# A change to a kernel

A Trainium2 kernel in Tile. Each change is traced through the code before it is run; then its result is given, and at the end why.

## The inputs

From the reference program:

~~~python
D_MODEL = 1024
BATCH = 1
SEQ = 256
DEPTH = 2
N_NSA_HEADS = 8
N_NSA_KV = 2
NSA_GROUP = N_NSA_HEADS // N_NSA_KV
N_SB_HEADS = 4
N_FOX_HEADS = 4
HEAD_DIM = D_MODEL // (N_NSA_HEADS + N_SB_HEADS + N_FOX_HEADS)
MIX_WIDTH = (N_NSA_HEADS + N_SB_HEADS + N_FOX_HEADS) * HEAD_DIM
ROPE_DIM = HEAD_DIM // 4
ROPE_THETA = 500000.0
CMP_BLOCK = 32
CMP_STRIDE = 16
CMP_HIDDEN = HEAD_DIM
SEL_BLOCK = 64
SEL_TOPK = 16
WINDOW = 512
Q_BLOCK = 128
SEL_Q_BLOCK = 32
MEM_LEN = 256
N_MEM_HEADS = 4
MEM_HEAD_DIM = 64
D_FF = 2816
CONV_WIDTH = 3
EPS = 1e-6
NSA_Q = N_NSA_HEADS * HEAD_DIM
NSA_KV = N_NSA_KV * HEAD_DIM
NSA_GATES = 3 * N_NSA_HEADS
SB_W = N_SB_HEADS * HEAD_DIM
FOX_W = N_FOX_HEADS * HEAD_DIM
IN_COLS = NSA_Q + 6 * NSA_KV + NSA_GATES + 3 * SB_W + 3 * FOX_W + N_FOX_HEADS
GRID_W = 64
CTX_LEN = 256
N_MOD = 6
DN_QK_HEADS = 8
DN_V_HEADS = 16
DN_HEAD_DIM = 128
DN_REP = DN_V_HEADS // DN_QK_HEADS
DN_KEY_W = DN_QK_HEADS * DN_HEAD_DIM
DN_CONV = 5
DN_CHUNK = 64
def setup_inputs(seed=0):
    out = dict(first_inputs(seed))
    for name, value in second_inputs(seed + 1).items():
        if name != "x":
            out[name + "_2"] = value
    return out
def setup_inputs(seed=0):
    import zlib
    import numpy as np
    out = dict(_drawn_inputs(seed))
    spreads = {}
    factors = {'norm_mix': 2.997,
     'b_forget': 3.286,
     'cmp_pe_k': 8.0,
     'norm_cross': 8.0,
     'norm_mem': 7.036,
     'conv_b': 4.113,
     'norm1_g_2': 6.154,
     'norm2_g_2': 35.747,
     'final_g_2': 7.392,
     'dn_norm_g_2': 8.0,
     'att_qn_g_2': 8.0,
     'att_kn_g_2': 8.0}
    for name, (base, spread) in spreads.items():
        noise = np.random.default_rng([zlib.crc32(name.encode()), seed]).standard_normal(out[name].shape)
        drawn = base * np.exp(spread * noise) if base else spread * noise
        out[name] = jnp.asarray(drawn.astype(out[name].dtype))
    for name, factor in factors.items():
        out[name] = (out[name] * factor).astype(out[name].dtype)
    return out
~~~

## The kernel

This version passes the check below. Parts that the changes do not touch are left out, as marked.

~~~python
import copy
import numpy as np
import concourse.bass as bass
import concourse.bacc as _bacc
import concourse.tile as tile
from concourse import mybir
from concourse._compat import with_exitstack
from concourse.bass_utils import run_bass_kernel_spmd
F32 = mybir.dt.float32
F32R = mybir.dt.float32r
I32 = mybir.dt.int32
U32 = mybir.dt.uint32
# ... lines 13 to 15 left out
PSUM = bass.MemoryType.PSUM
DRAM = bass.MemoryType.DRAM
D = 1024
S = 256
# ... lines 20 to 44 left out
def make_consts():
# ... lines 46 to 60 left out
    half = 8
# ... lines 62 to 64 left out
    for tt in range(2):
        sl = slice(tt * 128, tt * 128 + 128)
# ... lines 67 to 85 left out
    row, col = (t // 64).astype(f), (t % 64).astype(f)
# ... lines 87 to 89 left out
    for tt in range(2):
        sl = slice(tt * 128, tt * 128 + 128)
# ... lines 92 to 95 left out
    for nm, c in (("cst0", base), ("cst1", c1), ("cst2", c2), ("cst3", c3), ("cst4", c4)):
        o, parts = 0, []
# ... lines 98 to 106 left out
        self.parts, self.offs, self.n = [], {}, 0
# ... lines 108 to 114 left out
def first_layout(a):
# ... lines 116 to 148 left out
    for i in range(2):
        w2.append(np.concatenate([a["cmp_wk2"][i], a["cmp_wk2"][i], a["cmp_wv2"][i]], 1))
# ... lines 151 to 196 left out
    E.beside, E.due, E.rate, E.paced = steps, 0, rate, paced
# ... lines 198 to 207 left out
def weave(main, fill, a, b, E=None):
    t = 0
    for _ in main:
        t += a
        while t >= b:
            t -= b
            if E is None or E.last is None:
                next(fill, None)
            else:
                with E.tc.issue_after(E.last):
                    next(fill, None)
def drain(*gens):
    for g in gens:
        for _ in g:
# ... lines 222 to 225 left out
def setup(ctx, tc, aps, voffs):
    E = Env()
    E.nc, E.tc, E.a, E.voffs = tc.nc, tc, aps, voffs
    E.ctx = ctx
    nc = tc.nc
    E.cp = ctx.enter_context(tc.tile_pool(name="const", bufs=1))
    E.wp = E.ps = E.nb = E.wu = None
    E.sp = SPL
    E.cst, E.xps = {}, {}
    E.beside, E.due, E.rate, E.last, E.paced, E.first = None, 0, 0, None, 0, None
    load_const(E, E.cp, "cst0")
    E.ones = E.cp.tile([128, 128], F32, name="ones")
    nc.vector.memset(E.ones, 1.0)
    E.mhalf = E.cp.tile([128, 16], F32, name="mhalf")
    nc.gpsimd.memset(E.mhalf, -0.5)
    E.ident = C(E, "ident")
    E.vec = {}
    E.evn = 0
# ... lines 244 to 247 left out
    E.cst[name] = t
# ... lines 249 to 257 left out
    E.vec[pk] = t
def wtile(E, ap, off, kt, width):
    out = []
    per = max(1, E.wu // width)
# ... lines 262 to 272 left out
class psum:
    def __init__(self, E, name, **tags):
        self.E, self.tags, self.c = E, tags, E.tc.tile_pool(name=name + "ps", bufs=1, space=PSUM)
    def __enter__(self):
        self.old = self.E.ps, self.E.nb
        self.E.ps, self.E.nb = self.c.__enter__(), self.tags
    def __exit__(self, *e):
        self.c.__exit__(*e)
        self.E.ps, self.E.nb = self.old
class phase:
    def __init__(self, E, name, wb, side=None, wu=1024, **tags):
        self.wu = wu
        self.E, self.tags, self.name, self.wb, self.side = E, tags, name, wb, side
    def __enter__(self):
        E = self.E
        self.old = (E.ps, E.wp, E.nb, E.wu)
        self.c1 = E.tc.tile_pool(name=self.name + "ps", bufs=1, space=PSUM, side=self.side)
        self.c2 = E.tc.tile_pool(name=self.name + "wt", bufs=self.wb, side=self.side)
        E.wp, E.wu = self.c2.__enter__(), self.wu
        if self.tags:
            E.ps, E.nb = self.c1.__enter__(), self.tags
    def __exit__(self, *e):
        E = self.E
# ... lines 296 to 298 left out
        E.ps, E.wp, E.nb, E.wu = self.old
def bank(E, tag, name):
    ps, n = E.xps.get(tag) or (E.ps, E.nb[tag])
    return ps.tile([128, 512], F32, name=name, tag=tag, bufs=n)
def acc(E, name="acc"):
    return bank(E, "acc" if "acc" in E.nb else "ps", name)
def pst(E, name="ps"):
    return bank(E, "ps" if "ps" in E.nb else "S", name)
def acc2(E):
    return [acc(E), bank(E, "o" if "o" in E.nb else "acc", "acc")]
def mm(E, out, lhsT, rhs, start, stop):
    return E.nc.tensor.matmul(out, lhsT=lhsT, rhs=rhs, start=start, stop=stop)
def evac(E, out, in_):
    E.evn += 1
    if E.evn % 2:
        E.nc.scalar.copy(out, in_)
    else:
        E.nc.vector.tensor_copy(out, in_)
# ... lines 317 to 324 left out
def rstd(E, pool, x, n, w, name):
    nc = E.nc
    ss = pool.tile([128, n], F32, name=name + "ss", tag="ss")
    for t in range(n):
        dve = t % 2 and w == D
        sq = pool.tile([128, w], F32, name=name + "sq", **(dict(tag="xn", bufs=2) if dve else dict(tag="sq")))
# ... lines 331 to 336 left out
def norm_T(E, pool, x, gain, name, shift=None, tag=None, side=None):
    hT = pool.tile([128, 8, 256], F32, name=name, tag=tag or "hT")
    with E.tc.tile_pool(name=name + "n", bufs=1, side=side) as tmp:
        norm_T_(E, tmp, x, gain, name, shift, hT)
    return hT
def norm_T_(E, pool, x, gain, name, shift, hT):
# ... lines 343 to 345 left out
    for t in range(2):
# ... lines 347 to 351 left out
        xn.append(y)
    for c in range(8):
        if c % 2 == 0:
            p = pst(E)
# ... lines 356 to 382 left out
def lin_cols_(E, hT, ap, off, nt, fn):
    for t in range(nt):
        w = wtile(E, ap, off + t * D * 128, 8, 128)
        o = acc(E)[:, 0:256]
# ... lines 387 to 393 left out
def split(E, P, src, i):
# ... lines 395 to 397 left out
    l = P.tile([128, 512], F32R, name="sl", tag="l")[:, :n]
# ... lines 399 to 401 left out
    else:
        nc.scalar.copy(h, src)
    eng = nc.vector if lo else nc.gpsimd
    E.pin = eng.tensor_tensor(out=l, in0=src, in1=h.bitcast(F32), op=ALU.subtract).ins
    return h, l
def split_x(E, P, hT, name, xs=None, nb=0):
# ... lines 408 to 411 left out
    for k in range(n):
# ... lines 413 to 415 left out
        else:
            nc.scalar.copy(hi, hT[:, k])
# ... lines 418 to 423 left out
def lin_rows_split(E, P, xs, w, width, fn):
    p = [acc(E) for _ in range(2)]
# ... lines 426 to 437 left out
def lin_cols_split(E, P, xs, ap, off, nt, fn, tag="acc", nb=0, xf=None):
    nc = E.nc
    k0 = 4 if xf is not None else 0
    for t in range(nt):
        p = bank(E, tag, "acs")
# ... lines 443 to 457 left out
        if nb:
            s = P.tile([128, 256], F32, name="ssum", tag="s", bufs=2)
            nc.scalar.copy(s[:, nb:256], p[:, 256:512 - nb])
            nc.scalar.copy(s[:, 0:nb], p[:, 512 - nb:512])
# ... lines 462 to 465 left out
def softmax_pairs(E, pool, jobs, causal, scale):
# ... lines 467 to 470 left out
    def products(job):
        S_ = [bank(E, "S", "S"), bank(E, "S", "S")]
# ... lines 473 to 478 left out
    for ji, job in enumerate(jobs):
# ... lines 480 to 483 left out
        for g in range(2):
# ... lines 485 to 515 left out
            t = bank(E, "pt", "PTp")
# ... lines 517 to 519 left out
            nc.scalar.copy(pt[:, :n], t[:, :n])
# ... lines 521 to 535 left out
def cross_kv(E, PK, PM, i, memT_d):
# ... lines 537 to 543 left out
    lin_cols(E, mT, a["w_mk"], i * D * 256, 2, lambda t, p: evac(E, kmT[:, t], p))
    w = wtile(E, a["w_mv"], i * D * 256, 8, 256)
    lin_rows(E, mT, w, 256, lambda tt, p: evac(E, vm[:, tt], p))
    return kmT, vm
def first_layer(E, i, x, memT_d):
# ... lines 549 to 553 left out
    with tc.tile_pool(name=f"fl{i}", bufs=1) as P1:
# ... lines 555 to 570 left out
        def f1(tt, p):
            nc.vector.tensor_copy(qk[:, tt, 512:896], p[:, :384])
            for g in range(2):
                nc.scalar.copy(dup[:, tt, 2 + g],
                               p[:, 384 + g * 64:448 + g * 64][:, None, :].to_broadcast([128, 2, 64]))
        def f2(tt, p):
            evac(E, vr[:, tt, :512], p)
        def f3(tt, p):
            evac(E, vr[:, tt, 512:768], p[:, :256])
            nc.vector.tensor_copy(gl[:, tt], p[:, 256:284])
        w1, w2 = [], []
        for kv in range(2):
            t = E.wp.tile([128, 1024], F32, name=f"cw1{kv}", tag="w")
            nc.scalar.dma_start(t, a["cw1"][i * 2 + kv])
            w1.append(t)
# ... lines 586 to 604 left out
        for b in range(0, 6, 2):
            p = pst(E)
# ... lines 607 to 611 left out
            evac(E, qkT[:, b:b + 2].rearrange("p a b -> p (a b)"), p)
        kd = PQ.tile([128, 4, 256], F32, name="kd")
        for b in range(2):
            p = pst(E)
# ... lines 616 to 621 left out
            nc.scalar.copy(kd[64:128, 2 * b:2 * b + 2, 0:255], pv[64:128, :, 1:256])
        kb = PQ.tile([128, 2, 16, 30], F32, name="kb")
        hid_ps = acc(E, "hid")
# ... lines 625 to 639 left out
        p = pst(E)
# ... lines 641 to 652 left out
        pT = pst(E)
        for tt in range(2):
            p = pst(E)
# ... lines 656 to 672 left out
        evac(E, ptc, pT[:120, 0:256])
        class Nsa(Job):
# ... lines 675 to 677 left out
            def begin(self):
                j = self.j
                if self.br == 0:
                    Nsa.o[j] = o = bank(E, "o", "o")[:, :256]
# ... lines 682 to 692 left out
            def end(self):
                if self.br == 1:
                    evac(E, oT[:, self.j], Nsa.o[self.j])
        softmax_pairs(E, WK, [Nsa(j, br) for j in range(4) for br in range(2)], True, 1.0)
# ... lines 697 to 713 left out
        p = pst(E)
# ... lines 715 to 720 left out
        p2 = pst(E)
# ... lines 722 to 724 left out
        T, L, Z = [], [], []
        for hh in range(4):
            pr, g = hh // 2, hh % 2
            z = bank(E, "S", "Z")
# ... lines 729 to 736 left out
            nc.scalar.copy(at, z[:, :384])
            T.append(t1)
            Z.append(at)
# ... lines 740 to 743 left out
        for hh in range(4):
# ... lines 745 to 750 left out
            zi = bank(E, "S", "Zi")
# ... lines 752 to 754 left out
            zs.append(zi)
        for hh in range(4):
# ... lines 757 to 763 left out
            if g == 0:
                o = bank(E, "o", "o")[:, :256]
            pv_mm(E, o[g * 64:g * 64 + 64], lambda kb: vr[:, kb, 256 + hh * 64:320 + hh * 64], at, True, True, True)
            tick(E, 5)
            if g:
                evac(E, oT[:, 4 + pr], o)
        class Fox(Job):
            def __init__(self, pr):
                self.pr = pr
            def begin(self):
                self.o = bank(E, "o", "o")[:, :256]
# ... lines 775 to 785 left out
            def end(self):
                evac(E, oT[:, 6 + self.pr], self.o)
        softmax_pairs(E, WK, [Fox(pr) for pr in range(2)], True, 1.0)
# ... lines 789 to 797 left out
    with tc.tile_pool(name=f"fc{i}", bufs=1) as P1, tc.tile_pool(name=f"fcw{i}", bufs=2) as WK:
        hT = norm_T(E, P1, x, vec(f"norm_cross{i}"), "hcr")
        qT = P1.tile([128, 2, 256], F32, name="qT")
        lin_cols(E, hT, a["w_mq"], i * D * 256, 2, lambda t, p: evac(E, qT[:, t], p))
        oT = P1.tile([128, 2, 256], F32, name="oTc")
        class Cross(Job):
            def __init__(self, pr):
                self.pr = pr
            def begin(self):
                self.o = bank(E, "o", "o")[:, :256]
# ... lines 808 to 813 left out
            def end(self):
                evac(E, oT[:, self.pr], self.o)
        softmax_pairs(E, WK, [Cross(pr) for pr in range(2)], False, 0.125)
# ... lines 817 to 823 left out
    with tc.tile_pool(name=f"ff{i}", bufs=1) as P1, tc.tile_pool(name=f"ffw{i}", bufs=3) as WK, \
            tc.tile_pool(name=f"ffs{i}", bufs=FB) as PU:
        hT = norm_T(E, P1, x, vec(f"norm_ffn{i}"), "hff")
        xs = split_x(E, P1, hT, "xs")
        cw = [vec(f"conv_w{i}_{t}") for t in range(3)]
        cb = vec(f"conv_b{i}")
        aT = P1.tile([128, 2, 22, 256], F32R, name="aT")
        for t in range(22):
            cv = []
            def conv(half, o):
                ct = t + 22 * half
                u = WK.tile([128, 256], F32, name="cv", tag=f"cv{half}")
# ... lines 836 to 840 left out
                cv.append(u)
# ... lines 842 to 845 left out
            nc.scalar.copy(aT[:, 0, t], cv[0])
            nc.vector.tensor_tensor(out=aT[:, 1, t], in0=cv[0], in1=aT[:, 0, t].bitcast(F32), op=ALU.subtract)
        for n in range(2):
# ... lines 849 to 861 left out
            for tt in range(2):
                sl = x[tt][:, n * 512:n * 512 + 512]
                nc.vector.tensor_tensor(out=sl, in0=sl, in1=y[tt], op=ALU.add)
def bcast_row(E, pool, ap, n, name):
    t = pool.tile([128, n], F32, name=name)
    E.nc.scalar.dma_start(t, bass.AP(tensor=ap.tensor, offset=ap.offset, ap=[[0, 128], [1, n]]))
# ... lines 868 to 873 left out
def load_rows(E, pool, ap, name):
    x = []
    for t in range(2):
        xt = pool.tile([128, D], F32, name=f"{name}{t}")
        E.nc.scalar.dma_start(xt, ap[t * 128:t * 128 + 128])
        x.append(xt)
    return x
def first_block(E, pool, dram):
    nc, tc, a = E.nc, E.tc, E.a
    x = load_rows(E, pool, a["x"], "x")
    with tc.tile_pool(name="fb", bufs=1) as PB:
# ... lines 885 to 888 left out
        with tc.tile_pool(name="mem", bufs=1) as PM:
            memT = PM.tile([128, 8, 256], F32, name="memT")
            m = []
            for t in range(2):
                mt = PM.tile([128, D], F32, name=f"m{t}")
                nc.scalar.dma_start(mt, a["mem"][t * 128:t * 128 + 128])
                m.append(mt)
# ... lines 896 to 898 left out
            for c in range(0, 8, 2):
                p = pst(E)
# ... lines 901 to 904 left out
                evac(E, memT[:, c:c + 2].rearrange("p a b -> p (a b)"), p)
# ... lines 906 to 908 left out
        with tc.tile_pool(name="ffn", bufs=1) as PF:
# ... lines 910 to 912 left out
    return E.cp.tile([128, 48, 2], F32, name=f"ada{i}")
def ada(E, i, t, chunks, side=None):
    nc = E.nc
    b = V(E, "vec2", f"ab{i}")
    with E.tc.tile_pool(name=f"ada{i}{chunks[0]}", bufs=1, side=side) as P:
        for c in chunks:
            w = wtile(E, E.a["ada_w"], i * D * 6144 + c * D * 512, 8, 512)
            p = acc(E)
# ... lines 921 to 924 left out
            nc.scalar.copy(r, p[:, 0:128])
            q = pst(E)
# ... lines 927 to 931 left out
def ada_gain(E, t, par, st, g, name):
    nc = E.nc
    o = E.cp.tile([128, 8], F32, name=name)
    nc.vector.scalar_tensor_tensor(out=o, in0=t[:, (par + 1) * 8:(par + 2) * 8, st], scalar=1.0, in1=g,
                                   op0=ALU.add, op1=ALU.mult)
    sh = E.cp.tile([128, 8], F32, name=name + "s")
    nc.vector.tensor_copy(sh, t[:, par * 8:par * 8 + 8, st])
    return o, sh
def ada_row(E, pool, t, par, st, name):
    row = pool.tile([128, D], F32, name=name)
    for h in range(2):
        p = pst(E)
        for c in range(4):
            col = t[:, par * 8 + h * 4 + c, st:st + 1]
            mm(E, p[:, c * 128:c * 128 + 128], col.to_broadcast([128, 128]), E.ident, True, True)
        evac(E, row[:, h * 512:h * 512 + 512], p)
    return row
CH_TILE = (0, 1, 1, 0)
POS = (0, 2, 3, 1)
def dn_gates(E, P1, hT, side=None):
    nc, tc, a = E.nc, E.tc, E.a
    vec = lambda n: V(E, "vec2", n)
    G_ = Env()
    for n in ("beta", "nbeta", "bdec", "neG", "eGs", "g", "G"):
        setattr(G_, n, P1.tile([128, 4, 16], F32, name=n))
    G_.egl = P1.tile([128, 4, 2, 16], F32, name="egl")
    beta, g, G = G_.beta, G_.g, G_.G
    with tc.tile_pool(name="dng", bufs=1, side=side) as PA:
# ... lines 960 to 969 stand in the diff
            for half in range(2):
                dr = (half + s // 2) % 2
                sl = slice(half * 64, half * 64 + 64)
                o = CH_TILE[s] * 64 + dr * 32
                nc.vector.tensor_copy(beta[sl, s], p[sl, o:o + 16])
                nc.vector.tensor_copy(gr[sl, s], p[sl, o + 16:o + 32])
        nc.scalar.activation(beta, beta, AF.Sigmoid)
        nc.vector.tensor_scalar(G_.nbeta, beta, -1.0, None, op0=ALU.mult)
        dtb = vec("dtb").rearrange("p (s h) -> p s h", s=2)
        al = PA.tile([128, 2, 16], F32, name="al")
# ... lines 980 to 990 left out
        p = pst(E)
# ... lines 992 to 1004 left out
        for s in range(4):
            for half in range(2):
                dr = (half + s // 2) % 2
                o = 192 + half * 64 + s * 16
                nc.scalar.activation(G_.egl[:, s, dr], p[:, o:o + 16], AF.Exp)
# ... lines 1010 to 1013 left out
class banks:
    def __init__(self, E, name, side, **tags):
        self.E, self.name, self.side, self.tags = E, name, side, tags
    def __enter__(self):
        E = self.E
        self.c = E.tc.tile_pool(name=self.name, bufs=1, space=PSUM, side=self.side)
        ps = self.c.__enter__()
        E.xps = {t: (ps, n) for t, n in self.tags.items()}
    def __exit__(self, *e):
        self.c.__exit__(*e)
        self.E.xps = {}
def deltanet(E, x, A, B, gate, St_d, fresh, nm, side=None, late=None):
    nc, tc = E.nc, E.tc
    with tc.tile_pool(name=nm + "p", bufs=1, side=side) as P1:
        load_const(E, P1, "cst2")
        hT = norm_T(E, P1, x, A, "hdn", shift=B, side=side)
        with tc.tile_pool(name=nm + "s", bufs=1, side=side) as PS, tc.tile_pool(name=nm + "w", bufs=2, side=side) as WK, \
                tc.tile_pool(name=nm + "g", bufs=2, side=side) as PG, \
                tc.tile_pool(name=nm + "d", bufs=1, space=DRAM) as PD:
            dn_groups(E, P1, x, gate, St_d, fresh, hT, PG, PS, WK, PD, side, late)
def dn_groups(E, P1, x, gate, St_d, fresh, hT, PG, PS, WK, PD, side, late):
# ... lines 1035 to 1037 left out
    def proj(gi, res):
        kq = PG.tile([128, 4, 4, 2, 64], F32, name="kq")
        krow = PG.tile([128, 2, 4, 128], F32, name="krow")
        vrow = PG.tile([128, 2, 8, 128], F32, name="vrow")
        res.extend((kq, krow, vrow))
# ... lines 1043 to 1045 left out
    def proj_(parts, kq, krow, vrow):
        for kind, cidx in parts:
            st = {}
            def fconv(t, p):
                ct = cidx * 4 + t
# ... lines 1051 to 1055 left out
                                                   in1=u[:, os], op0=ALU.mult, op1=ALU.add)
                xs = WK.tile([128, 256], F32, name="cvs")
                uv = u.rearrange("p (c t) -> p c t", c=4)
                xv = xs.rearrange("p (c t) -> p c t", c=4)
                nc.scalar.activation(xv[:, 0:2], uv[:, 0::3], AF.Silu)
                nc.scalar.activation(xv[:, 2:4], uv[:, 1:3], AF.Silu)
                if kind >= 2:
                    pt = pst(E)
                    nc.tensor.transpose(pt[:, 0:128], xs[:, 0:128], E.ident)
                    nc.tensor.transpose(pt[:, 128:256], xs[:, 128:256], E.ident)
                    evac(E, vrow[:, :, (kind - 2) * 4 + t], pt[:, 0:256].rearrange("p (a d) -> p a d", a=2))
                    return
                for ti in range(2):
                    if t == 0:
                        st[ti] = pst(E) if cidx % 2 else bank(E, ("kq", "tx", "su", "ps")[2 * kind + ti], "st")
                    nc.tensor.transpose(st[ti][:, t * 128:t * 128 + 128], xs[:, ti * 128:ti * 128 + 128], E.ident)
                if t < 3:
                    return
                ss = WK.tile([128, 2, 4], F32, name="cvr")
                for ti in range(2):
                    for j in range(4):
                        sq = WK.tile([128, 128], F32, name="cvq")
                        nc.scalar.activation(sq, st[ti][:, j * 128:j * 128 + 128], AF.Square,
                                             accum_out=ss[:, ti, j:j + 1])
                ss = rsqrt(E, WK, ss, 1.0, "l2")
                if kind == 0:
                    nc.vector.tensor_scalar(ss, ss, 128.0 ** -0.5, None, op0=ALU.mult)
                s0 = 1 - kind
                for ti in range(2):
                    rows = krow[:, ti] if kind else WK.tile([128, 4, 128], F32, name="qrow", bufs=1)
                    nc.vector.tensor_tensor(out=rows, in0=st[ti].rearrange("p (j d) -> p j d", j=4),
                                            in1=ss[:, ti, :, None].to_broadcast([128, 4, 128]), op=ALU.mult)
                    pt = pst(E)
# ... lines 1089 to 1091 left out
                    nc.scalar.copy(kq[:, :, 2 * ti, s0], pv[:, :, 0])
                    nc.vector.tensor_copy(kq[:, :, 2 * ti + 1, 1 - s0], pv[:, :, 1])
            yield from lin_cols_(E, hT, a["dn_w_in"], cidx * D * 512, 4, fconv)
    def decay(gi, res):
# ... lines 1096 to 1098 left out
        for s in range(4):
            sg = s // 2
            U = C(E, f"U{sg}")
            p = pst(E)
            for hh in range(8):
                h = gi * 8 + hh
                for half in range(2):
                    sl = slice(half * 64, half * 64 + 64)
                    mm(E, p[sl, hh * 64:hh * 64 + 64], G_.g[sl, s, h:h + 1].to_broadcast([64, 64]),
                       U[sl, half * 64:half * 64 + 64], True, True)
# ... lines 1109 to 1113 left out
        for sg in range(2):
            sl = slice(2 * sg, 2 * sg + 2)
            nc.scalar.activation(N[:, sl], N[:, sl], AF.Exp)
# ... lines 1117 to 1120 left out
    def mats(gi, kq, res):
# ... lines 1122 to 1125 left out
        hs = slice(gi * 8, gi * 8 + 8)
        for ti, (cl, ch) in enumerate(((0, 1), (2, 3))):
            p = pst(E)
            for h in range(4):
                o = h * 128
                mm(E, p[0:64, o:o + 128], kq[:, h, cl, 0], kq[:, h, cl].rearrange("p a t -> p (a t)"), True, True)
                mm(E, p[64:128, o:o + 64], kq[:, h, ch, 1], kq[:, h, ch, 1], True, True)
                mm(E, p[64:128, o + 64:o + 128], kq[:, h, ch, 1], kq[:, h, ch, 0], True, True)
            evac(E, kk[:, ti].rearrange("p h n -> p (h n)"), p)
# ... lines 1135 to 1138 left out
        for s in range(4):
            ti, sg = CH_TILE[s], s // 2
            kv = kk[:, ti]
# ... lines 1142 to 1144 left out
            nc.vector.tensor_tensor(out=N[:, s], in0=N[:, s],
                                    in1=G_.nbeta[:, s, hs, None].to_broadcast([128, 8, 64]), op=ALU.mult)
# ... lines 1147 to 1172 left out
        T = Nm
# ... lines 1174 to 1177 left out
        nc.scalar.dma_start(mf(dT)[0:64], Tf[0:64])
        nc.scalar.dma_start(mf(dT)[64:128], Rf[64:128])
        Tc = PS.tile([128, 4, 8, 32], F32, name="Tc", bufs=1)
        for s in range(4):
            for half in range(2):
                dr = (half + s // 2) % 2
                for b in range(2):
                    r0 = half * 64 + b * 32
                    nc.sync.dma_start(Rc[r0:r0 + 32, s, :, b * 32:b * 32 + 32],
                                      dR[dr, s, :, b].rearrange("h j i -> j h i"))
                    if b == dr:
# ... lines 1189 to 1212 stand in the diff
        St = PS.tile([128, 2, 8, 128], F32, name="St")
        std = St_d.rearrange("p (d h e) -> p d h e", d=2, h=16)[:, :, gi * 8:gi * 8 + 8]
        if not fresh:
            nc.sync.dma_start(St, std)
        for s in range(4):
            ti, sg = CH_TILE[s], s // 2
            zero = fresh and s == 0
            last = s == 3 and not fresh
            for qh in range(4):
                tick(E, 4)
                yield
                hs = slice(2 * qh, 2 * qh + 2)
                gh = slice(gi * 8 + 2 * qh, gi * 8 + 2 * qh + 2)
                ov = ob[:, ti, hs]
                X = vrow[:, ti, hs]
                if not zero:
# ... lines 1229 to 1236 stand in the diff
                            mm(E, o[r:r + 64].rearrange("p h e -> p (h e)"), kq[:, qh, POS[c], sl],
                               St[:, dr, hs].rearrange("p h e -> p (h e)"), True, True)
                    for e in range(2):
                        h = gi * 8 + 2 * qh + e
                        nc.vector.scalar_tensor_tensor(out=X[:, e], in0=kx[:, e], scalar=G_.neG[:, s, h:h + 1],
                                                       in1=vrow[:, ti, 2 * qh + e], op0=ALU.mult, op1=ALU.add)
                    qs = ov if sg == 0 else WK.tile([128, 2, 128], F32, name="qs")
                    for e in range(2):
                        h = gi * 8 + 2 * qh + e
                        nc.scalar.mul(qs[:, e], qx[:, e], G_.eGs[:, s, h:h + 1])
                    if sg:
                        nc.gpsimd.tensor_tensor(out=ov, in0=ov, in1=qs, op=ALU.add)
                pb = bank(E, "tx", "tx")
                pv, po = (pb[:, j * 256:j * 256 + 256].rearrange("p (h e) -> p h e", h=2) for j in range(2))
                for e in range(2):
                    for half in range(2):
                        r = half * 64
                        mm(E, pv[r:r + 64, e], Rc[r:r + 64, s, 2 * qh + e], X[r:r + 64, e], True, True)
                vn = WK.tile([128, 2, 128], F32, name="vn")
                for e in range(2):
                    nc.scalar.mul(vn[:, e], pv[:, e], G_.beta[:, s, gi * 8 + 2 * qh + e:gi * 8 + 2 * qh + e + 1])
                if not last:
                    vd = WK.tile([128, 2, 128], F32, name="vd")
                    nc.vector.tensor_tensor(out=vd, in0=pv, in1=G_.bdec[:, s, gh, None].to_broadcast([128, 2, 128]),
                                            op=ALU.mult)
                for e in range(2):
                    for half in range(2):
                        r, ro = half * 64, (1 - half) * 64
                        mm(E, po[ro:ro + 64, e], qkT[r:r + 64, s, 2 * qh + e], vn[r:r + 64, e], True, True)
                if zero:
                    nc.scalar.copy(ov, po)
                else:
# ... lines 1269 to 1287 stand in the diff
        sz = PS.tile([128, 8, 256], F32, name="sz")
        res.append(sz)
        for hg in range(2):
            yield from lin_cols_(E, hT, a["dn_w_in"], (8 + gi * 2 + hg) * D * 512, 4,
                     lambda t, p: nc.scalar.activation(sz[:, hg * 4 + t], p, AF.Silu))
    def zproj2(res, xo, wo):
        sz = PS.tile([128, 8, 256], F32, name="sz")
        res.append(sz)
        for k in range(0, 8, 4):
            x2, src = xo[k // 4], hT[:, k:k + 4]
            nc.scalar.copy(x2[:, :, 0:256], src)
            nc.gpsimd.tensor_tensor(out=x2[:, :, 256:512], in0=src, in1=x2[:, :, 0:256].bitcast(F32), op=ALU.subtract)
        for t in range(8):
# ... lines 1301 to 1303 left out
            nc.scalar.copy(h, w)
            nc.gpsimd.tensor_tensor(out=l, in0=w, in1=h.bitcast(F32), op=ALU.subtract)
            p = acc(E)[:, 0:256]
# ... lines 1307 to 1313 left out
    def output(gi, ob, sz, xo, ws_):
        ob, sz = ob[0], sz[0]
        for hg in range(2):
            for tt in range(2):
                o = ob[:, tt, hg * 4:hg * 4 + 4]
                r = rstd(E, WK, [o[:, e] for e in range(4)], 4, 128, "on")
                pt = pst(E)
# ... lines 1321 to 1324 left out
                for j, c in enumerate(((3, 0), (2, 1))[tt]):
                    sl = (slice(None), slice(hg * 4, hg * 4 + 4), slice(c * 64, c * 64 + 64))
                    nc.vector.scalar_tensor_tensor(out=sz[sl], in0=pv[:, :, j * 64:j * 64 + 64], scalar=vec("dng"),
                                                   in1=sz[sl], op0=ALU.mult, op1=ALU.mult)
                if tt:
                    src = sz[:, hg * 4:hg * 4 + 4]
                    x2 = PG.tile([128, 4, 512], F32R, name="xo", tag=("vrow", "qkT")[hg])
                    xo.append(x2)
                    nc.scalar.copy(x2[:, :, 0:256], src)
# ... lines 1334 to 1336 left out
        for n in range(2):
            w = wtile(E, a["dn_w_out"], (n * 2 + gi) * D * 512, 8, 512)
            def fo(tt, p):
                y = WK.tile([128, 512], F32, name="yo", bufs=1)
                nc.vector.tensor_tensor(out=y, in0=p, in1=g1[:, n * 512:n * 512 + 512], op=ALU.mult)
                sl = x[tt][:, n * 512:n * 512 + 512]
                nc.vector.tensor_tensor(out=sl, in0=sl, in1=y, op=ALU.add)
            if n == 0:
                wo = [PG.tile([128, 2, 2, 512], F32R, name="wo", tag=t) for t in (("kq", "Rc", "kq", "Rc") if gi else ("kq", "Rc"))]
# ... lines 1346 to 1348 left out
            for k in range(8):
                if k % 2 == 0:
                    ws = wo[(n * 4 + k // 2) % len(wo)]
                    for j in range(2):
                        nc.scalar.copy(ws[:, 0, j], w[k + j])
# ... lines 1354 to 1367 left out
    da, db, pa, pb, za, zb, oa, ob, g1, xo, wo = ([] for _ in range(11))
# ... lines 1369 to 1372 left out
    E.first = None
# ... lines 1374 to 1391 left out
def peer_route(E, P, PI, WK, i, lin, done):
# ... lines 1393 to 1412 left out
    for cidx in range(4):
        q = PI.tile([128, 4, 256], F32, name="pq", bufs=2)
        lin(a["peer_wq"], i * D * 2048 + cidx * D * 512, 4, lambda t, p: evac(E, q[:, t], p))
        for tt in range(2):
            p = pst(E)
            for t in range(4):
                mm(E, p[:, t * 128:t * 128 + 128], q[:, t, tt * 128:tt * 128 + 128], skT[:, cidx * 4 + t], True, True)
            nc.scalar.copy(sc[tt][:, cidx * 4:cidx * 4 + 4].rearrange("p a b -> p (a b)"), p)
        drain(top(0, range(cidx * 4, cidx * 4 + 4)))
    yield
    for tt in range(2):
# ... lines 1424 to 1442 left out
        for c in range(2):
# ... lines 1444 to 1463 left out
            idf.append(r)
# ... lines 1465 to 1477 left out
def peer_prep(E, x, A, B, h_d, ix_d, gt_d, ixT):
    nc, tc = E.nc, E.tc
    def done(t, idx, gate, idf):
        nc.sync.dma_start(ix_d[t * 128:t * 128 + 128], idx)
        nc.sync.dma_start(gt_d[t * 128:t * 128 + 128], gate.rearrange("p h a -> p (h a)"))
        if t == 0:
            xf = WK.tile([128, 128], F32, name="xf")
            nc.vector.tensor_copy(xf, idx)
            p = pst(E)
            nc.tensor.transpose(p[:, 0:128], xf, E.ident)
            nc.vector.tensor_copy(ixT, p[:, 0:128])
    with phase(E, "pq", 1, side="right", acc=1, ps=1), tc.tile_pool(name="cp", bufs=1, side="right") as P, \
            tc.tile_pool(name="pcw", bufs=2, side="right") as WK:
        with phase(E, "pqw", 4, side="right"), tc.tile_pool(name="cpi", bufs=1, side="right") as PI:
            hT = norm_T(E, PI, x, A, "hp", shift=B, side="right")
            for t in range(2):
                for c in range(0, 8, 4):
                    p = pst(E)
# ... lines 1496 to 1498 left out
                    evac(E, h, p)
# ... lines 1500 to 1530 left out
def gather_sum_pe(E, P, R, s, ixT, co_d, y_d):
# ... lines 1532 to 1534 left out
    p = bank(E, "gy", "gy")
    nc.tensor.transpose(p[:, 0:16], cr, E.ident[0:16, 0:16])
    nc.scalar.copy(cT, p[:, 0:16])
    for t in range(0, 16, 4):
        gs = []
        for j in range(4):
# ... lines 1541 to 1544 left out
            gs.append(g)
            if j < 3:
                yield
        for n in range(2):
            p = bank(E, "gy", "gy")
# ... lines 1550 to 1552 left out
            nc.scalar.copy(gs[0][:, n * 512:n * 512 + 512], p)
        nc.sync.dma_start(y_d[s * 16 + t:s * 16 + t + 4], gs[0][0:128:32])
        yield
class Few:
    def __init__(self, E, P, R, nb, h_d, D_):
        self.E, self.P, self.R, self.n, self.nb, self.h_d = E, P, R, nb // 16, nb, h_d
# ... lines 1559 to 1571 left out
        self.E.nc.gpsimd.indirect_dma_start(out=g, out_offset=None, in_=self.E.a[tab],
                                            in_offset=bass.IndirectOffsetOnAxis(ap=self.ix[:, s, k:k + 1], axis=0))
        return g
    def steps(self, z):
# ... lines 1576 to 1588 left out
        for s in range(self.n):
            y = self.P.tile([128, D], F32, name=f"fy{s}")
            yield from gather_sum(self.E, self.R, self.ix[:, s], self.c[:, s], y)
            self.y.append(y)
    def finish(self, WK, x, g2):
        E, nc, nb = self.E, self.E.nc, self.nb
        p = bank(E, "gp", "yf")[:, 0:8 * nb].rearrange("p (c t) -> p c t", c=8)
# ... lines 1596 to 1600 left out
        for n in range(2):
            cs = slice(n * 512, n * 512 + 512)
            p = bank(E, "gp", "yT")[0:nb]
# ... lines 1604 to 1606 left out
class Dense:
    def __init__(self, E, P, i, x, few):
        self.E, self.i, self.few = E, i, few
# ... lines 1610 to 1612 left out
        self.left, self.at = 128, {}
        self.sl = P.tile([128, 4, 256], F32, name="sl")
        self.iota = P.tile([128, 128], F32, name="iota")
        E.nc.gpsimd.iota(self.iota, pattern=[[1, 128]], base=0, channel_multiplier=0,
                         allow_small_or_imprecise_dtypes=True)
    def prep(self, P, PU, nm):
        E, nc, tc = self.E, self.E.nc, self.E.tc
        with tc.tile_pool(name=nm + "w", bufs=2) as WK:
            fl = lambda t: t.rearrange("p h a -> p (h a)")
            lin = lambda *z: lin_cols_split(E, PU, self.xs, *z, tag="y", nb=self.nb, xf=self.xf)
            def done(t, idx, gate, idf):
                if t == 0 and self.few:
                    self.few.route(idx, gate)
                p = pst(E)
                for j, src in enumerate((idf[0], idf[1], gate)):
                    nc.tensor.transpose(p[:, j * 128:j * 128 + 128], fl(src), E.ident)
                nc.scalar.copy(self.sl[:, 0:3, t * 128:t * 128 + 128], p[:, 0:384].rearrange("p (j t) -> p j t", j=3))
                nc.scalar.mul(self.sl[:, 3, t * 128:t * 128 + 128], p[:, 256:384], -1.0)
# ... lines 1631 to 1633 left out
    def up(self, c, PU, n):
        E, nc, a = self.E, self.E.nc, self.E.a
        T, o1 = self.T, 2 * self.T
        p = bank(E, "y", "au")
        us = []
        for o in (4, 0):
            ut = E.wp.tile([128, 512], F32, name="ut", tag="w")
            nc.sync.dma_start(ut, a["peer_ut"][self.i, c, :, o:o + 4].rearrange("p k e -> p (k e)"))
            us.append(ut)
# ... lines 1643 to 1656 left out
        if self.nb:
            nc.scalar.copy(cf, p[:, T:o1])
# ... lines 1659 to 1668 left out
    def spread(self, WK, t, n):
        E, nc = self.E, self.E.nc
# ... lines 1671 to 1673 left out
        col = lambda j, k: self.sl[:, j, t + k:t + k + 1]
# ... lines 1675 to 1678 left out
        nc.vector.tensor_tensor(out=R, in0=self.iota[:, None, :].to_broadcast([128, 4, 128]),
                                in1=self.sl[:, 0, t:t + 4, None].to_broadcast([128, 4, 128]), op=ALU.is_equal)
        p = bank(E, "gp", "gp")
# ... lines 1682 to 1685 left out
        for h in range(2):
# ... lines 1687 to 1691 left out
            if m < 64:
                nc.scalar.copy(g[:, :, m:64], ph[:, :, m:64])
# ... lines 1694 to 1705 left out
    def down(self, PV, n, cs):
        E, nc, a = self.E, self.E.nc, self.E.a
        T = self.T
        first, last = self.left == 128, self.left == len(cs)
        if first:
            self.y = [bank(E, "y", "y")[:, 0:2 * T] for _ in range(4)]
        self.left = self.left - len(cs) or 128
        for c in cs:
# ... lines 1714 to 1718 left out
            end = last and c == cs[-1]
            if c % FD == FD - 1:
                for k in range(4):
                    mm(E, self.y[k][:, 0:T], vt[:, k * 128:k * 128 + 128], g, False, end)
                continue
            gs = PV.tile([128, 2, T], F32R, name="gs", bufs=4)
            nc.scalar.copy(gs[:, 0], g)
# ... lines 1726 to 1731 left out
    def finish(self, P, n, x, g2):
        E, nc, nb, T = self.E, self.E.nc, self.nb, self.T
# ... lines 1734 to 1742 left out
        for t in (1, 0):
            p = bank(E, "gp", "yT")
# ... lines 1745 to 1747 left out
def peer_in(E, x, A, B, nm, nb, h_d):
    Pc = E.tc.tile_pool(name=nm + "s", bufs=1, side="right")
    P = Pc.__enter__()
    with psum(E, nm + "q", ps=4), E.tc.tile_pool(name=nm + "l", bufs=1) as PL:
        hT = norm_T(E, P, x, A, "hp", shift=B)
        xs = split_x(E, P, hT[:, 4:8], "xs", nb=nb)
        if nb:
            h = PL.tile([nb, 8, 128], F32, name="hrow")
            for c in range(0, 8, 4):
                p = pst(E)
                for j in range(4):
                    E.nc.tensor.transpose(p[0:nb, j * 128:j * 128 + 128], hT[:, c + j, 0:nb], E.ident)
                evac(E, h[:, c:c + 4].rearrange("p c d -> p (c d)"), p[0:nb])
            E.nc.sync.dma_start(h_d[0:nb], h.rearrange("p c d -> p (c d)"))
    return Pc, (hT, xs)
def lat_peer(E, i, Pc, xf, g2, nm, out, h_d=None, beside=None, mid=None):
    nc, tc = E.nc, E.tc
    nb = NB[i]
    T = 256 - nb
    with psum(E, nm, **DPS), tc.tile_pool(name=nm + "x", bufs=1) as PW, \
            tc.tile_pool(name=nm + "b", bufs=GB) as PB, tc.tile_pool(name=nm + "d", bufs=1, space=DRAM) as PD:
# ... lines 1769 to 1771 left out
        M = Dense(E, PW, i, xf, few)
        with tc.tile_pool(name=nm + "G", bufs=1) as PG:
            M.G = [PG.tile([128, 64, T], F32, name="G0")]
            with tc.tile_pool(name=nm + "r", bufs=1) as P:
# ... lines 1776 to 1782 left out
            if beside is not None:
                wait(M.sl[:, 0, 255:256])
# ... lines 1785 to 1788 left out
            with tc.tile_pool(name=nm + "H", bufs=1) as PH:
                M.G.append(PH.tile([128, 64, T], F32, name="G1"))
                drain(ups)
                with tc.tile_pool(name=nm + "k", bufs=2) as WK:
# ... lines 1793 to 1826 left out
DPS = dict(acc=1, ps=1, gp=2, y=4)
# ... lines 1828 to 1833 left out
    two = lambda t: t.rearrange("p (d two) -> p d two", two=2)
# ... lines 1835 to 1838 left out
def head_norm(E, WK, src, nh, dst):
# ... lines 1840 to 1842 left out
    for tt in range(2):
        r = WK.tile([128, nh, 128], F32, name="hrw", bufs=2)
        nc.scalar.copy(r.rearrange("p h d -> p (h d)"), src[tt])
# ... lines 1846 to 1848 left out
        rows.append(r)
# ... lines 1850 to 1866 left out
def heads_T(E, y, nh, dst):
    pt = pst(E)
    for h in range(nh):
        E.nc.tensor.transpose(pt[:, h * 128:h * 128 + 128], y[:, h], E.ident)
    evac(E, dst, pt[:, :nh * 128].rearrange("p (h t) -> p h t", h=nh))
def ctx_keys(E, PK, g2, A, B, xc_d, yc_d, kn):
# ... lines 1873 to 1875 left out
    with tc.tile_pool(name="ck", bufs=1) as P1, phase(E, "ckp", 4):
        with tc.tile_pool(name="cx", bufs=1) as PX:
# ... lines 1878 to 1885 left out
        p = [bank(E, "gp", "kv") for _ in range(2)]
# ... lines 1887 to 1889 left out
        for tt in range(2):
            evac(E, v[:, tt], p[tt][:, 256:512])
# ... lines 1892 to 1898 left out
def attention(E, xl, A, B, g1, kc, vc):
    nc, tc, a = E.nc, E.tc, E.a
    with tc.tile_pool(name="atp", bufs=1) as P, tc.tile_pool(name="atw", bufs=2) as WK, \
            tc.tile_pool(name="ats", bufs=4) as PU:
# ... lines 1903 to 1906 left out
        with tc.tile_pool(name="ath", bufs=1) as PH:
            hT = norm_T(E, PH, xl, A, "hat", shift=B)
            split_x(E, P, hT, "xs", xs)
        def rows(n, nh, gcs, dst):
            w = wtile(E, a["att_w_in"], n * D * 512, 8, 512)
            p = []
            lin_rows_split(E, PU, xs, w, 512, lambda tt, q: p.append(q))
            if n == 2:
                for tt in range(2):
                    evac(E, v[:, tt], p[tt][:, 256:512])
# ... lines 1917 to 1924 left out
        def logits(h):
            S_ = []
            for tt in range(2):
                s = bank(E, "S", "S")
# ... lines 1929 to 1931 left out
                S_.append(s)
            return S_
        nxt = logits(0)
        for h in range(8):
# ... lines 1936 to 1940 left out
            for tt in range(2):
# ... lines 1942 to 1950 left out
                t = pst(E)
                for kb in range(4):
                    nc.tensor.transpose(t[:, kb * 128:kb * 128 + 128], p[:, kb * 128:kb * 128 + 128], E.ident)
                evac(E, pt[:, :, tt * 128:tt * 128 + 128], t.rearrange("p (k q) -> p k q", k=4))
            o = acc(E, "o")[:, 0:256]
            for kb in range(4):
                mm(E, o, (vc, v)[kb // 2][:, kb % 2, g * 128:g * 128 + 128], pt[:, kb], kb == 0, kb == 3)
            nc.scalar.copy(os[:, h, 0:256], o)
            nc.vector.tensor_tensor(out=os[:, h, 256:512], in0=o, in1=os[:, h, 0:256].bitcast(F32), op=ALU.subtract)
        for n in range(2):
            w = wtile(E, a["att_w_out"], n * D * 512, 8, 512)
            def fo(tt, p):
                y = WK.tile([128, 512], F32, name="yo")
                sl = xl[tt][:, n * 512:n * 512 + 512]
                nc.vector.tensor_tensor(out=y, in0=p, in1=g1[:, n * 512:n * 512 + 512], op=ALU.mult)
                nc.vector.tensor_tensor(out=sl, in0=sl, in1=y, op=ALU.add)
# ... lines 1967 to 1969 left out
    E.cs = E.cp.tile([128, 8, 32], F32, name="cs")
# ... lines 1971 to 1974 left out
def build(ctx, tc, aps, out, voffs):
    E = setup(ctx, tc, aps, voffs)
    nc, a = E.nc, aps
    vec = lambda n: V(E, "vec2", n)
    load_vec(E, E.cp, "vec2")
    second_cond(E)
    dram = ctx.enter_context(tc.tile_pool(name="spill", bufs=1, space=DRAM))
    St_d = dram.tile([128, 4096], F32, name="St_d")
    xc_d, hc_d, yc_d, x_d, hl_d = (dram.tile([256, D], F32, name=n + "_d") for n in ("xc", "hc", "yc", "x", "hl"))
    ix_d, gt_d, co_d = (dram.tile([256, 128], t, name=n + "_d") for n, t in (("ix", I32), ("gt", F32), ("co", F32)))
    def store(d, x):
        for t in range(2):
            nc.sync.dma_start(d[t * 128:t * 128 + 128], x[t])
    DNB = dict(acc=2, ps=3, kq=1, tx=1, su=1)
    PBc = tc.tile_pool(name="bg", bufs=1, side="right")
    PB = PBc.__enter__()
    PCc = tc.tile_pool(name="ctxp", bufs=1, side="right")
    PC = PCc.__enter__()
    with phase(E, "pc", 4, side="right", **DNB), \
            tc.tile_pool(name="stc", bufs=1, side="right") as PS:
        xc = load_rows(E, PC, a["ctx"], "xc")
        m0 = ada_tile(E, 0)
        drain(ada(E, 0, m0, range(4), side="right"))
        A, B = ada_gain(E, m0, 0, 1, vec("n10"), "a1c")
        def gate(res):
            yield from ada(E, 0, m0, range(4, 12), side="right")
            res.append(ada_row(E, PS, m0, 2, 1, "g1c"))
        deltanet(E, xc, A, B, gate, St_d, True, "dc", side="right")
# ... lines 2003 to 2005 left out
    F = copy.copy(E)
    def gathers():
# ... lines 2008 to 2013 left out
        G = copy.copy(F)
# ... lines 2015 to 2017 left out
        with tc.tile_pool(name="ga", bufs=GA, side="right") as R:
            sums = chain(*(lambda s=s: gather_sum_pe(G, PB, R, s, ixT, co_d, yc_d) for s in range(8 - NL)))
            for s in range(16):
                for k, _ in enumerate(gather_dot(G, PB, R, s, ix, gt, hc_d, co_d)):
# ... lines 2022 to 2030 left out
    with tc.tile_pool(name="xres", bufs=1) as PX:
        with phase(F, "pf", 8, acc=1, o=1, S=4):
# ... lines 2033 to 2036 left out
        with phase(E, "pl", 4, **DNB), tc.tile_pool(name="stl", bufs=1) as PS:
            m1 = ada_tile(E, 1)
            def gate(res):
                yield from ada(E, 1, m1, range(12))
                res.append(ada_row(E, PS, m0, 2, 0, "g1l"))
            def late(col):
                nc.vector.tensor_scalar(z, col, 0.0, 0.0, op0=ALU.is_ge, op1=ALU.mult)
                nc.vector.tensor_scalar(ix, ix, z, None, op0=ALU.add)
                for s in range(8 - NL, 8):
                    y = R.tile([128, D], F32, name="y", bufs=1)
                    yield from gather_sum(E, R, ix[:, s - 8 + NL], c[:, s - 8 + NL], y)
                    for n in range(2):
                        p = pst(E)
                        mm(E, p[0:16], C(E, "sets")[:, 48:64], y[:, n * 512:n * 512 + 512], True, True)
                        evac(E, y[0:16, n * 512:n * 512 + 512], p[0:16])
# ... lines 2052 to 2080 left out
    def rows():
        x.extend(load_rows(E, ctx.enter_context(tc.tile_pool(name="xlast", bufs=1, side="right")), x_d, "x1"))
        att.append(tc.tile_pool(name="attk", bufs=1, side="right"))
        att.append(att[0].__enter__())
        return x
    def keys():
        with tc.tile_pool(name="ckn", bufs=1) as P:
# ... lines 2088 to 2093 left out
    with tc.tile_pool(name="attg", bufs=1) as PA, phase(E, "pz", 8, S=4, acc=2, ps=2):
# ... lines 2095 to 2105 left out
    with tc.tile_pool(name="fin", bufs=1) as P:
# ... lines 2107 to 2110 left out
def kernel(**inputs):
# ... lines 2112 to 2120 left out
    for k, v in L.items():
# ... lines 2122 to 2124 left out
        aps[k] = nc.dram_tensor(n, v.shape, mybir.dt.from_np(v.dtype), kind="ExternalInput").ap()
    out = nc.dram_tensor("out_0_dram", (S, D), F32, kind="ExternalOutput").ap()
# ... lines 2127 to 2130 left out
~~~

## The check

Each version is built for the chip and then run in the instruction-level simulator with its race detector on. The run must end, and the outputs must be finite and agree with the reference within bounds. A version can fail by a data race, a semaphore race, a deadlock, NaN or inf, wrong values, a read of memory that it has not written, or a refusal by the build. The simulator fills memory that was never written with NaN and refuses most reads of bytes that still belong to an earlier tile. Tile gives a tile its slot at its first write; tiles of one tag take their slots in the order in which the code first writes them, while other ready work may be reordered; a deadlock over slots is found when the kernel is built.

## Change 1, to the kernel above

~~~diff
--- before.py
+++ after.py
@@ -960,10 +960,10 @@
         w = wtile(E, a["dn_w_in"], 12 * D * 512, 8, 64)
         p = acc(E)
         for ti in range(2):
-            for half in range(2):
-                c = (0, 3, 1, 2)[ti * 2 + half]
-                o = p[half * 64:half * 64 + 64, ti * 64:ti * 64 + 64]
-                for k in range(8):
+            for k in range(8):
+                for half in range(2):
+                    c = (0, 3, 1, 2)[ti * 2 + half]
+                    o = p[half * 64:half * 64 + 64, ti * 64:ti * 64 + 64]
                     mm(E, o, hT[:, k, c * 64:c * 64 + 64], w[k], k == 0, k == 7)
         gr = PA.tile([128, 4, 16], F32, name="gr")
         for s in range(4):
@@ -1189,24 +1189,28 @@
                         nc.scalar.dma_start(Tc[r0:r0 + 32, s], dT[dr, s, :, b].rearrange("h j i -> j h i"))
         res[:] = qkT, Rc, N, Tc
     def mats2(Rc, N, Tc):
-        for s in range(4):
+        for s0 in range(2):
             p = bank(E, "sx" if "sx" in E.nb else "ps", "zt")
             zt = WK.tile([128, 8, 32], F32, name="zt")
-            for half in range(2):
-                dr = (half + s // 2) % 2
-                rj = half * 64 + dr * 32
-                ri = half * 64 + (1 - dr) * 32
-                cj, ci = dr * 32, (1 - dr) * 32
-                for h in range(8):
+            parts = []
+            for s in (s0, s0 + 2):
+                for half in range(2):
+                    dr = (half + s // 2) % 2
+                    parts.append((s, half * 64 + dr * 32, half * 64 + (1 - dr) * 32, (1 - dr) * 32))
+            for h in range(8):
+                for s, rj, ri, ci in parts:
                     i = mm(E, p[ri:ri + 32, h * 32:h * 32 + 32], N[rj:rj + 32, s, h, ci:ci + 32],
                            Tc[rj:rj + 32, s, h], True, True).ins
                     E.first = E.first or i
-                evac(E, zt[ri:ri + 32].rearrange("p h n -> p (h n)"), p[ri:ri + 32, 0:256])
-                for h in range(8):
+            evac(E, zt.rearrange("p h n -> p (h n)"), p[:, 0:256])
+            yield
+            for h in range(8):
+                for s, rj, ri, ci in parts:
                     mm(E, p[rj:rj + 32, 256 + h * 32:288 + h * 32], zt[ri:ri + 32, h],
                        Rc[ri:ri + 32, s, h, ci:ci + 32], True, True)
+            for s, rj, ri, ci in parts:
                 evac(E, Rc[rj:rj + 32, s, :, ci:ci + 32], p[rj:rj + 32, 256:512].rearrange("p (h n) -> p h n", n=32))
-                yield
+            yield
     def scan(gi, res, kq, krow, vrow, qkT, Rc):
         ob = PS.tile([128, 2, 8, 128], F32, name="ob", tag="N" if gi else "ob", bufs=1)
         res.append(ob)
@@ -1229,8 +1233,8 @@
                     kqb = bank(E, "kq", "kq")
                     X = WK.tile([128, 2, 128], F32, name="X")
                     kx, qx = (kqb[:, j * 256:j * 256 + 256].rearrange("p (h e) -> p h e", h=2) for j in range(2))
-                    for sl in range(2):
-                        for dr in range(2):
+                    for dr in range(2):
+                        for sl in range(2):
                             c = s if dr == 0 else 3 - s
                             r = sl * 64
                             o = (kx, qx)[(sl + dr + sg) % 2]
@@ -1269,19 +1273,20 @@
                     nc.vector.tensor_tensor(out=ov, in0=po, in1=ov, op=ALU.add)
                 if last:
                     continue
+                pS = bank(E, "su", "su").rearrange("p (d n) -> p d n", d=2)
                 for dr in range(2):
                     r = ((dr + sg) % 2) * 64
-                    pS = bank(E, "su", "su")
-                    E.last = mm(E, pS[:, 0:256], krow[r:r + 64, ti, qh], vd[r:r + 64].rearrange("p h e -> p (h e)"),
+                    E.last = mm(E, pS[:, dr], krow[r:r + 64, ti, qh], vd[r:r + 64].rearrange("p h e -> p (h e)"),
                                 True, True).ins
-                    if zero:
-                        nc.scalar.copy(St[:, dr, hs].rearrange("p h e -> p (h e)"), pS[:, 0:256])
-                        continue
+                if zero:
+                    nc.scalar.copy(St[:, :, hs].rearrange("p d h e -> p d (h e)"), pS)
+                    continue
+                for dr in range(2):
                     for e in range(2):
                         h = 2 * qh + e
                         nc.vector.scalar_tensor_tensor(
                             out=St[:, dr, h], in0=St[:, dr, h], scalar=G_.egl[:, s, dr, gi * 8 + h:gi * 8 + h + 1],
-                            in1=pS[:, e * 128:e * 128 + 128], op0=ALU.mult, op1=ALU.add)
+                            in1=pS[:, dr, e * 128:e * 128 + 128], op0=ALU.mult, op1=ALU.add)
         if fresh:
             nc.sync.dma_start(std, St)
     def zproj(gi, res):
~~~

### Trace

1. The diff, hunk by hunk.
 - `dn_gates`: the `k` loop moves outside `half`, so two accumulation groups are open at once in the bank of `p = acc(E)`.
 - `mats2`: one `ps`/`sx` bank and one `zt` now serve the pair (s0, s0+2). Four row/column tiles are interleaved per `h`, there is one evacuation of `zt`, and a yield falls between the two stages.
 - `scan`, `kqb`: the `sl` and `dr` loops swap.
 - `scan`, `su`: one bank `pS` [128, 2, 256] replaces two successive takes of tag `su`. Both `dr` products go in before any evacuation. The `zero` copy covers both directions.

2. `dn_gates`. Do the two open groups clear each other's bits? For ti=0, half=0 writes partitions 0-63, columns 0-63, and half=1 writes 64-127 in the same columns. Trip k=0 starts both, k=1..6 add, and k=7 stops both. The Trainium skill's PSUM page makes a `first_mm` clear only the bank times the quadrants its output writes. Quadrants {0,1} and {2,3} are disjoint. The starts at ti=1 clear bits over ti=0's columns, but those groups are complete and the data stays. `hT[:, k, ...]` contracts over 128 rows, so there is one row tile. Index `c` is computed as before. The sums are unchanged.

3. `mats2`, the index table.
 - s0=0, s=0: half 0 has dr=0, rj=0, ri=32, ci=32; half 1 has dr=1, rj=96, ri=64, ci=0.
 - s0=0, s=2: half 0 has dr=1, rj=32, ri=0, ci=0; half 1 has dr=0, rj=64, ri=96, ci=32.
 - s0=1 (s=1, 3) gives the same tiles, since 1//2=0 and 3//2=1.
 The four ri are {32, 64, 0, 96}, so every partition of `p[:, 0:256]` is written before `evac(E, zt..., p[:, 0:256])`. No unwritten PSUM is read.

4. `mats2`, values. Stage 2 reads `zt[ri:ri + 32, h]`, which holds the same part's stage 1 product, with `Rc[ri:ri + 32, s, h, ci:ci + 32]`. It writes `p[rj:rj + 32, 256 + h * 32:288 + h * 32]`, and the last lines copy that to `Rc[rj:rj + 32, s, :, ci:ci + 32]`. The last trip, h=7, ends at column 512. Each product is one matmul, so cleared bits on neighbouring columns cost nothing. The Rc blocks written (rows rj) differ from those read (rows ri) within one s.

5. `mats2`, row tiles. Do different row tiles meet in one bank × quadrant? Stage 1 sends row tile 0 to quadrant 1, 96 to 2, 32 to 0 and 64 to 3. Stage 2 sends row tile ri to quadrant rj: 32 to 0, 64 to 3, 0 to 1, 96 to 2. Each quadrant hears from one row tile only, in both stages. The PSUM page lets different column tiles access one bank at the same time, on disjoint partitions, and its measured collision is for one bank × quadrant. Its quoted guide warns about row tiles sharing a bank in general, so a little doubt stays, but no quadrant is shared here.

6. `mats2`, the yield. `p` now lives across a yield with `ps=3`. Two trips times two yields equals the old four, so pacing against the scan keeps its count. Could other work take all three slots and wait on `p`? Stage 2 needs only `zt` and `Rc`, not a later `ps` tile. The code that interleaves the generators is partly left out, including the lines of `tick`, so this stays unproved rather than closed. No cycle shows in the printed lines.

7. `kqb` loops. For s=0, sg=0 the new order gives (dr,sl) = (0,0) to kx rows 0-63, (0,1) to qx rows 64-127, (1,0) to qx rows 0-63, (1,1) to kx rows 64-127. The old order gave the same four destinations. `c` depends on dr only and `r` on sl only. `kq[:, qh, POS[c], sl]` spans 128 rows, so one row tile covers all. Each output is a single start/stop matmul. Reordering alters no value.

8. `su`, shapes. `pS` is 512 fp32 split as d=2, n=256, which fills one 2 KiB bank. The zero copy reads `[128, 2, 256]` and writes `St[:, :, hs]` as `[128, 2, 256]`; h steps 128 and e steps 1, so (h e) merges. The update reads `pS[:, dr, e * 128:e * 128 + 128]`, the right half. Does the second start wipe the first product? It clears bits only, and neither product accumulates. The data would be right if the two writes were apart in time.

9. `su`, row tiles. Are the two writes apart? For s=0, sg=0: dr=0 gives r=0, so `krow[0:64, ti, qh]` against `vd[0:64]` is a K=64 matmul in row tile 0, writing `pS[:, 0]` on all 128 partitions, columns 0-255. dr=1 gives r=64, so `krow[64:128, ...]` is row tile 64, writing `pS[:, 1]` on all 128 partitions, columns 256-511. A middle trip, s=2, sg=1, swaps them: r=64, then r=0. Both products land in the same bank and all four quadrants, 256 columns each.

10. What orders them? Formerly `pS = bank(E, "su", "su")` stood inside the `dr` loop. With `su=1`, the second product had to wait until the copy or the `scalar_tensor_tensor` pair had read the first bank. That wait is gone: the matmuls are adjacent on TensorE and share one tile. Both need only `krow` and `vd`, ready together. Queue order is not separation here. The TensorE page has tiles on different row groups run concurrently, starting about 4 ns apart. The PSUM page says two TensorE writes from different row tiles of one tiling mode into one bank × quadrant collide: an error at 4 or more columns. Disjoint columns do not help, since the bank is the unit. Tile gives two TensorE instructions on one tile queue order only, and excepts exactly this case from its bank safety. No line closes this one.

11. Contrast with neighbours. `pv` in `scan` sends row tile r to partitions r, and `decay` sends `sl` to `sl`: different quadrants. `po` crosses the tiles but waits for `vn`, which reads `pv`. Only the new `pS` pair puts two row tiles of one tiling mode into one quadrant without a wait.

12. Weighing. The gate, `mats2` and `kqb` hunks hold on the printed lines, with a small slot doubt in step 6. The `su` hunk breaks at the first state update, s=0, qh=0 of the context pass, and repeats on every non-last step. The expected failure is a PSUM bank conflict between the two `krow` matmuls, reported as a race; a clean pass would need the checker not to model row-tile concurrency.

Verdict before the run: it fails with a data race (chance of passing: 8 in 100).

### Result

The version failed with a data race.

~~~text
PsumBankConflict: PSUM bank conflict (core 0): PE WRITE(su_1754) and the earlier PE WRITE(su_1754) both use PSUM bank 7, partitions 0-31, and nothing orders them: the earlier instruction is PE instruction #789 and engine PE is only synchronized with PE instructions through #759. PSUM collision: two Tensor Engine matmuls from different row tiles (stationary operands at SBUF partitions 0 and 64, tiling mode 64x128) write the same PSUM bank quadrant (partitions 0-127 and 0-127) without ordering. The PE array runs different row tiles of one tiling mode concurrently; on trn2 this is NRT error 1004 (PSUM_COLLISION) at 4 or more fp32 columns per matmul and silently wrong sums at 1-2 columns.
Prior Instruction I-1755 :  PE Matmult out=[dt.float32@su_1754_set:[[512, 128], [1, 256]]] in=[dt.float32@vd_1747_set:[[256, 64], [1, 256]], dt.float32@krow_567_set:[[1024, 64], [1, 128]]] start_tensor_calc=True stop_tensor_calc=True tile_size=(64, 128) tile_position=(0, 0) 
Current Instruction I-1756 :  PE Matmult out=[dt.float32@su_1754_set+256:[[512, 128], [1, 256]]] in=[dt.float32@vd_1747_set+16384:[[256, 64], [1, 256]], dt.float32@krow_567_set+65536:[[1024, 64], [1, 128]]] start_tensor_calc=True stop_tensor_calc=True tile_size=(64, 128) tile_position=(64, 0)  update:S[PE_49]+=2
~~~

## Trying a fix

Steps 9 and 10 found it: I-1755 and I-1756 are the `dr` products, `krow` and `vd` at SBUF partitions 0 and 64, both into `su_1754`, bank 7. A repair must put the first half's evacuation between them; the hoisted bank can stay.

~~~diff
--- before.py
+++ after.py
@@ -1279,8 +1279,7 @@
                     E.last = mm(E, pS[:, dr], krow[r:r + 64, ti, qh], vd[r:r + 64].rearrange("p h e -> p (h e)"),
                                 True, True).ins
-                if zero:
-                    nc.scalar.copy(St[:, :, hs].rearrange("p d h e -> p d (h e)"), pS)
-                    continue
-                for dr in range(2):
+                    if zero:
+                        nc.scalar.copy(St[:, dr, hs].rearrange("p h e -> p (h e)"), pS[:, dr])
+                        continue
                     for e in range(2):
                         h = 2 * qh + e
~~~

Each half of `pS` is now read before the second product is traced. Tile orders two engines on one bank of a tensor, so that product waits for the reader, and through it for the first. `pv` and `po` in `pb` already rely on this. No bank is added. The remaining risk is a fault hidden later, chiefly the `mats2` pairing and its yields in the left-out driver. Chance of passing: 86 in 100.

The patched version passed the check.

The pass confirms the cure: each second product now waits until the first half has been read. No chip ran the patched version. It gives up the two adjacent products and the joint zero copy, but keeps the one bank. "A repair must put the first half's evacuation between them" is too strong: a separate bank for each product would also keep them apart, though `DNB` already asks for all 8 banks (2 + 3 + 1 + 1 + 1), so another tag would have to give one up. "Each half of `pS` is now read before the second product" is true of the first half only.

## Why change 1 failed

The rule stands on the PSUM page of the Trainium skill: two row tiles of one tiling mode must not write one bank × quadrant unordered, even in disjoint columns. Tile leaves two TensorE writes to one tile, with no other engine's access between them, in queue order, which does not keep row tiles apart. Before the change, `su=1` with a take inside the `dr` loop supplied the wait.

A chip would be harmed: the page measured error 1004 at 4 or more fp32 columns per matmul, and these write 256 (not run here).

The trace in hindsight. The forecast of the trace was right, and steps 9 and 10 decided it.

Step 6 is false in one point. The removed `yield` stood inside the `half` loop, so the old `mats2` yielded 4 × 2 = 8 times and the new one yields 2 × 2 = 4 times. The pacing count is halved, not kept, and the old `p` already lived across the yield between its two halves. The slip did not bear on the failure.

The patched version keeps the new `mats2`, gate and `kqb` loops, so its pass answers the doubts of steps 5 and 6 for the simulator. On a chip, step 5's doubt has not been tested.

To carry over. When a change merges two PSUM tiles into one bank, check the start partitions of the stationary operands. If matmuls from different row tiles of one tiling mode (here K=64, from partitions 0 and 64) write a common quadrant of that bank, the old slot wait between them may have been the only thing that ordered them.
